# A change to a kernel

A Trainium2 kernel in raw Bass. Each change is traced through the code before it is run; then its result is given, and at the end why.

## The inputs

From the reference program:

~~~python
D_MODEL = 1024
BATCH = 1
SEQ = 512
DEPTH = 1
D_MIX = D_MODEL
POOL_WIDTH = D_MIX // 4
POOL_WINDOWS = (2, 4, 8, 16)
POOL_GROUP = POOL_WIDTH // len(POOL_WINDOWS)
ATT_WIDTH = D_MIX - POOL_WIDTH
HEAD_DIM = 64
N_ATT_HEADS = ATT_WIDTH // HEAD_DIM
DILATED_GROUPS = ((128, 1), (512, 4), (2048, 16))
ATT_BLOCK = 128
N_BUCKETS = 32
MAX_DISTANCE = 2048
N_EXPERTS = 32
TOP_K = 4
D_FF = D_MODEL
SWIGLU_LIMIT = 7.0
SWIGLU_ALPHA = 1.702
MOE_BLOCK = 128
RMS_EPS = 1e-5
NEG_INF = -1e30
kernel_name = 'hybrid_pool_dilated_attn_moe'
_drawn_inputs = setup_inputs
def setup_inputs(seed: int = 0) -> dict:
    key = jax.random.key(seed)
    ks = jax.random.split(key, 16)
    f32 = jnp.float32
    n_in = POOL_WIDTH + 3 * ATT_WIDTH
    nrm = lambda k, shape, scale: jax.random.normal(k, shape, f32) * scale
    return {
        'x': jax.random.normal(ks[0], (BATCH, SEQ, D_MODEL), f32),
        'norm1_g': 1.0 + nrm(ks[1], (DEPTH, D_MODEL), 0.05),
        'w_in': nrm(ks[2], (DEPTH, D_MODEL, n_in), D_MODEL ** -0.5),
        'pool_w': nrm(ks[3], (DEPTH, len(POOL_WINDOWS), POOL_GROUP, POOL_GROUP), POOL_GROUP ** -0.5),
        'pool_scale': 1.0 + nrm(ks[4], (DEPTH, POOL_WIDTH), 0.1),
        'rel_bias': nrm(ks[5], (N_BUCKETS, N_ATT_HEADS), 0.5),
        'w_out': nrm(ks[6], (DEPTH, D_MIX, D_MODEL), D_MIX ** -0.5),
        'norm2_g': 1.0 + nrm(ks[7], (DEPTH, D_MODEL), 0.05),
        'router_w': nrm(ks[8], (DEPTH, D_MODEL, N_EXPERTS), D_MODEL ** -0.5),
        'router_b': nrm(ks[9], (DEPTH, N_EXPERTS), 0.01),
        'w_gate_up': nrm(ks[10], (DEPTH, N_EXPERTS, D_MODEL, 2 * D_FF), D_MODEL ** -0.5),
        'b_gate_up': nrm(ks[11], (DEPTH, N_EXPERTS, 2 * D_FF), 0.02),
        'w_down': nrm(ks[12], (DEPTH, N_EXPERTS, D_FF, D_MODEL), D_FF ** -0.5),
        'b_down': nrm(ks[13], (DEPTH, N_EXPERTS, D_MODEL), 0.02),
        'final_g': 1.0 + nrm(ks[14], (D_MODEL,), 0.05),
    }
def setup_inputs(seed=0):
    import zlib
    import numpy as np
    out = dict(_drawn_inputs(seed))
    spreads = {}
    factors = {'b_gate_up': 5.538, 'b_down': 6.299}
    for name, (base, spread) in spreads.items():
        noise = np.random.default_rng([zlib.crc32(name.encode()), seed]).standard_normal(out[name].shape)
        drawn = base * np.exp(spread * noise) if base else spread * noise
        out[name] = __import__('jax').numpy.asarray(drawn.astype(out[name].dtype))
    for name, factor in factors.items():
        out[name] = (out[name] * factor).astype(out[name].dtype)
    return out
~~~

## The kernel

This version passes the check below. Parts that the changes do not touch are left out, as marked.

~~~python
import math
from contextlib import ExitStack
import concourse.bass as bass
import numpy as np
from concourse import mybir
F32 = mybir.dt.float32
F16 = mybir.dt.float16
I32 = mybir.dt.int32
U32 = mybir.dt.uint32
ALU = mybir.AluOpType
ACT = mybir.ActivationFunctionType
AX = mybir.AxisListType
P = 128
D = 1024
S = 512
TT = S // P
KT = D // P
# ... lines 18 to 27 left out
E = 32
# ... lines 29 to 34 left out
CH = 32
# ... lines 36 to 41 left out
UNIT = 2048
RING = 18
MIX_RING = 12
MIXR = KT * S + 64
# ... lines 46 to 58 left out
SOON = 2
# ... lines 60 to 64 left out
C_ID, C_TRI, C_ONE = 0, 128, 256
# ... lines 66 to 70 left out
C_PART = 467
# ... lines 72 to 82 left out
BSPLIT = 4
BPIECE = 5 * Q // BSPLIT
BSTEP = CH // BSPLIT
# ... lines 86 to 128 left out
def program(nc, x, w_in, w_out, norm1, norm2, final_g, rel_bias, pool_w, pool_scale, router_w,
# ... lines 130 to 135 left out
    with ExitStack() as ctx:
        def sb(name, shape, dt=F32):
            return ctx.enter_context(nc.sbuf_tensor(name, shape, dt))
        def sem(name):
            return ctx.enter_context(nc.semaphore(name))
        def psum(name, banks):
            return ctx.enter_context(nc.psum_tensor(name, [P, 512 * banks], F32))
        bank01, bank2, bank3, bank4, bank56, bank7 = (psum("bank01", 2), psum("bank2", 1), psum("bank3", 1),
                                                      psum("bank4", 1), psum("bank56", 2), psum("bank7", 1))
        bank = [bank01[:, 0:512], bank01[:, 512:1024], bank2, bank3, bank4, bank56[:, 0:512], bank56[:, 512:1024], bank7]
# ... lines 146 to 149 left out
        hT = sb("hT", [P, KT, S])
        mixr = arena[:, MIX_RING * UNIT:MIX_RING * UNIT + MIXR]
        mixT = mixr[:, 0:KT * S].rearrange("p (k s) -> p k s", k=KT)
        gain = sb("gain", [P, D])
        cst = sb("cst", [P, C_END])
        rw = sb("rw", [P, KT, E + 1])
        bias_row = sb("bias_row", [P, BPIECE])
        rb = sb("rb", [P, E])
        relb = sb("relb", [BUCKETS + 1, HEADS])
        pw = sb("pw", [P, 2, PG])
        pscale = sb("pscale", [P, 2])
        work = arena[:, MIX_RING * UNIT + MIXR:]
        warm = hT[:, KT - 1, :]
        ident = cst[:, C_ID:C_ID + P]
        tri_c = cst[:, C_TRI:C_TRI + P]
        ones = cst[:, C_ONE:C_ONE + P]
        st = sb("st", [P, 96])
        ssq, rstd = st[:, 0:4], st[:, 4:8]
        neg_max, row_sum, row_inv = st[:, 8:10], st[:, 10:12], st[:, 12:14]
        row_max = st[:, 14:16]
        eps = st[:, 16:17]
        gates, gsum, ginv = st[:, 20:36], st[:, 36:40], st[:, 40:44]
        lacking = st[:, 56:57]
        job_r, job_p, keep_s = st[:, 44:48], st[:, 48:48 + LISTS], st[:, 52:52 + LISTS]
        qk = work[:, 0:2048].rearrange("p (b w s) -> p b w s", b=2, w=2)
        v = work[:, 2048:5120].rearrange("p (t c) -> p t c", t=TT)
        prob = work[:, 5120:7680].rearrange("p (h n) -> p h n", h=2)
        probT = work[:, 7680:10240].rearrange("p (h n) -> p h n", h=2)
        btab = work[:, 10240:12288].rearrange("p (b h n) -> p b h n", b=2, h=2)
        hbuf = work[:, 5120:7168].rearrange("p (b d) -> p b d", b=2)
        sq_junk = work[:, 7680:8704]
        r_sb = work[0:HEADS, 8704:8704 + RLEN]
        sel_sb = work[0:BUCKETS + 1, 9344:9344 + RLEN]
# ... lines 183 to 188 stand in the diff
        topi = work[:, o + 160:o + 192].bitcast(U32).rearrange("p (t k) -> p t k", t=TT)
        topf = work[:, o + 192:o + 224].rearrange("p (t k) -> p t k", t=TT)
        sorting = work[:, o + 288:o + 288 + 2 * TT * TOPK]
        pairwise = work[:, o + 224:o + 224 + TT * TOPK * TOPK].rearrange("p (t j k) -> p t j k", t=TT, j=TOPK)
        chose = work[:, o + 224:o + 736].rearrange("p (t k e) -> p t k e", t=TT, k=TOPK)
        mask = work[:, o + 736:o + 800].bitcast(F16).rearrange("p (t e) -> p t e", t=TT)
        tri16 = work[:, 11568:11632].bitcast(F16)
        ones16 = work[:, 11632:11696].bitcast(F16)
        rank = work[:, o + 864:o + 992].rearrange("p (t e) -> p t e", t=TT)
        pos4 = work[:, o + 992:o + 1120].rearrange("p (t e) -> p t e", t=TT)
        cnt = work[:, o + 1120:o + 1152]
        nblk = work[:, o + 1152:o + 1184]
        tmp32 = work[:, o + 1184:o + 1216]
        blk_end = work[:, o + 1216:o + 1248]
        before = work[:, o + 1248:o + 1280]
        jcol = work[:, o + 1280:o + 1296]
        jdiag = work[:, 11696:11696 + ROWS * JOBS_MAX]
        over = work[:, o + 1296:o + 1296 + E * (BLOCKS - 1)].rearrange("p (e b) -> p e b", e=E)
        jobs_f = work[:, 9824:9824 + ROWS * JOBS_MAX].rearrange("p (r n) -> p r n", r=ROWS)
        jobs_i = sb("jobs_i", [P, ROWS, JOBS_MAX], I32)
        njobs_i = sb("njobs_i", [P, 8], I32)
        ahead = sb("ahead", [16, 2, 4])
        gu = work[:, 8128:9152].rearrange("p (b n) -> p b n", b=2)
        sg = work[:, 11568:12080].rearrange("p (b n) -> p b n", b=2)
        bt = gain[:, 0:4 * Q]
        bt_third = hT[:, 3, Q:2 * Q]
        act_q = [hT[:, 1, Q:2 * Q], work[:, 9152:9152 + Q]]
        yb_pair = hT[:, 6, :]
        yb_third = hT[:, 7, 0:Q]
        final_gain = ring[:, MIX_RING, 0:D]
# ... lines 219 to 229 left out
        hot = work[:, 10240:10240 + TT * LISTS * P // 2].bitcast(F16).rearrange("p (t n) -> p t n", t=TT)
        slot = work[:, 11264:11264 + LISTS * P // 2].bitcast(F16)
        pcol = work[:, 11520:11528].bitcast(F16)[:, 0:3 * TT].rearrange("p (t n) -> p t n", t=TT)
        idx_t = work[:, 11536:11536 + 2 * LISTS].rearrange("p (c n) -> p c n", c=LISTS)
        idx_g = work[:, 11552:11552 + NCH].bitcast(U32)
        idx_s = work[:, 11560:11560 + 2].bitcast(U32)
        xg = hT[:, 0:2, :].rearrange("p a (c n) -> p (a c) n", c=2)
        xT = hT[:, 2:4, :].rearrange("p a (c n) -> p (a c) n", c=2)
        aT_pair = hT[:, 4, :].rearrange("p (k c s) -> p k c s", k=KT, c=2)
        aT_third = hT[:, 5, 0:Q].rearrange("p (k s) -> p k s", k=KT)
# ... lines 240 to 245 left out
        ssq_done = sem("ssq_done")
        sqrt_done = sem("sqrt_done")
        router_scaled = sem("router_scaled")
        h_done = sem("h_done")
        tr_done = sem("tr_done")
        tr_act = sem("tr_act")
        tr_dve = sem("tr_dve")
        relb_one = sem("relb_one")
        r_mm, r_copied, r_out = sem("r_mm"), sem("r_copied"), sem("r_out")
        bt_in = [sem(f"bt_in{b}") for b in range(2)]
        proj_done = sem("proj_done")
        proj_act = sem("proj_act")
        u_pad = sem("u_pad")
        pooled = sem("pooled")
        poolmm = sem("poolmm")
        pool_out = sem("pool_out")
        score_done = sem("score_done")
        score_read = sem("score_read")
        negmax_done = sem("negmax_done")
        exp_done = sem("exp_done")
        inv_done = sem("inv_done")
        norm_done = sem("norm_done")
        pt_done = sem("pt_done")
        pt_dve, pt_act = sem("pt_dve"), sem("pt_act")
        pv_done = sem("pv_done")
        att_out = sem("att_out")
        op_done = sem("op_done")
        op_half, x2_half = sem("op_half"), sem("x2_half")
        h2_last, half_routed = sem("h2_last"), sem("half_routed")
        warm_set = sem("warm_set")
# ... lines 276 to 281 stand in the diff
        h2_out = [sem(f"h2_out{b}") for b in range(2)]
        lg_done, lg_copied = sem("lg_done"), sem("lg_copied")
        step = sem("step")
        mask_done = sem("mask_done")
        rank_mm, cnt_mm = sem("rank_mm"), sem("cnt_mm")
        jdiag_done, jobs_mm, jobs_done = sem("jdiag_done"), sem("jobs_mm"), sem("jobs_done")
        gate_in, gate_exp = sem("gate_in"), sem("gate_exp")
        xg_zero = sem("xg_zero")
        hot_done = sem("hot_done")
        idx_mm = sem("idx_mm")
        idx_done = sem("idx_done")
        gathered_first, gathered = [sem(f"gathered_first{c}") for c in range(NCH)], sem("gathered")
        x_done = sem("x_done")
        bias_zero, bias_in, bias_spread = sem("bias_zero"), sem("bias_in"), sem("bias_spread")
        gu_done = sem("gu_done")
        gu_read = sem("gu_read")
        gate_clamped, up_clamped = sem("gate_clamped"), sem("up_clamped")
        prod_done, sig_done = sem("prod_done"), sem("sig_done")
        actq_done, act_done = sem("actq_done"), sem("act_done")
        dn_done, third_done, y_done = sem("dn_done"), sem("third_done"), sem("y_done")
        scattered = sem("scattered")
        ranks_in = [sem(f"ranks_in{k}") for k in range(TOPK - 1)]
        last_in = [sem(f"last_in{t}") for t in range(TT)]
        sum_done, fin_done, out_done = sem("sum_done"), sem("fin_done"), sem("out_done")
        tail_scaled, tail_ready, tail_done = sem("tail_scaled"), sem("tail_ready"), sem("tail_done")
        pstep = sem("pstep")
# ... lines 308 to 313 stand in the diff
        @block.sync
        def _(sp):
            def groups_before(n):
                return V_GROUPS + 2 * max(n - V_UNITS, 0)
            def load_x(t):
                sp.dma_start(xs[:, t, :], xv[t]).then_inc(x_in[t], 16)
            load_x(0)
            sp.dma_start(cst[:, :], consts).then_inc(cst_in, 16)
            load_x(1)
            for n in range(PRE):
                if n >= MIX_RING:
                    sp.wait_ge(proj_done, groups_before(n - MIX_RING + 1))
                s = mix_slot(n)
                if n < IN_UNITS:
                    src = w_in[n]
                else:
                    a = (n - IN_UNITS) * 2 * P
                    src = w_out[a:a + 2 * P, :].rearrange("(k p) n -> p k n", p=P)
                dst = ring[:, s, :] if n < IN_UNITS else ring[:, s, :].rearrange("p (k n) -> p k n", k=2)
                sp.dma_start(dst, src).then_inc(mix_full[s], 16)
                if n < 2:
                    load_x(2 + n)
                if n == V_UNITS:
                    for dst, src in ((relb[0:BUCKETS, :], rel_bias), (sel_sb, selector), (rw[:, :, :], router_w),
                                     (rb[:, :], router_b[0].partition_broadcast(P)), (pw[:, :, :], pool_w),
                                     (pscale[:, :], pool_scale)):
                        sp.dma_start(dst, src).then_inc(small_in, 16)
            def ring_slot(half, u):
                return u + JOB_UNITS if half and u < HALF else u
            def wait_read(job, u, low=None):
                if u + 2 == KT:
                    sp.wait_ge(gu_done, low + AHEAD)
                elif u + 2 == JOB_UNITS:
# ... lines 347 to 413 left out
            last = more * 2 + 1
# ... lines 415 to 422 left out
            load_part(expert(last), last, 1, late, more * 2, counted(last))
# ... lines 424 to 443 left out
        def _(pe):
# ... lines 445 to 450 left out
            def transposes(src, groups, parts=range(2)):
                for g in parts:
                    if groups >= 2:
                        pe.wait_ge(tr_act if g == 0 else tr_dve, groups // 2)
                    for k in range(4):
                        mm = pe.transpose(bank[4 + g][:, k * P:(k + 1) * P],
                                          src[:, (4 * g + k) * P:(4 * g + k + 1) * P], ident)
# ... lines 458 to 468 left out
            def project_unit(unit):
                pe.wait_ge(mix_full[mix_slot(unit)], 16)
                for half in range(2):
                    w = ring[:, mix_slot(unit), :].rearrange("p (k n) -> p k n", k=KT)
                    b = projection_bank()
                    for k in range(KT):
                        mm = pe.matmul(b[:, :], w[:, k, half * P:(half + 1) * P], hT[:, k, :],
# ... lines 476 to 480 left out
            def project_values(t):
                pe.wait_ge(tr_act, t + 1)
                pe.wait_ge(tr_dve, t + 1)
                for g, units in enumerate((range(2), range(2, V_UNITS))):
                    b = projection_bank()
                    for n, unit in enumerate(units):
# ... lines 487 to 489 left out
                        for k in range(KT):
                            mm = pe.matmul(b[:, n * 256:(n + 1) * 256], hT[:, k, t * P:(t + 1) * P], w[:, k, :],
# ... lines 492 to 506 left out
            def flip(pr, i):
# ... lines 508 to 512 left out
                for h in range(2):
                    for kb in range(i + 1):
                        a = (tri(i) + kb) * P
                        mm = pe.transpose(bank[4 + h][:, kb * P:(kb + 1) * P], prob[:, h, a:a + P], ident)
# ... lines 517 to 531 left out
            def project_out(t, n, ks):
                b = bank[2 * (t % 2) + n][:, :]
                for k in ks:
                    s = mix_slot(IN_UNITS + k // 2)
                    if t == 0 and n == 0 and k % 2 == 0:
                        pe.wait_ge(mix_full[s], 16 * ((IN_UNITS + k // 2) // MIX_RING + 1))
                    c = (k % 2) * D + n * 512
                    mm = pe.matmul(b, mixT[:, k, t * P:(t + 1) * P], ring[:, s, c:c + 512],
                                   start=(k == 0), stop=(k == KT - 1))
                    if n == 1 and k == KT - 1:
                        mm.then_inc(op_done, 1)
                    elif t == TT - 1 and n == 0 and k == KT - 1:
                        mm.then_inc(op_half, 1)
                    elif t == TT - 1 and n == 1 and k % 2 == 1:
                        mm.then_inc(out_used, 1)
            def first_tile_parts():
# ... lines 548 to 550 left out
                for u in range(2 * (KT - 2)):
# ... lines 552 to 554 left out
                    project_out(0, n, range(k, k + 1))
                    if u % 3 == 2:
                        yield
            def second_tile_parts():
                pe.wait_ge(score_read, TT * PAIRS)
                for k in range(KT - 2):
                    for n in range(2):
                        project_out(1, n, range(k, k + 1))
# ... lines 563 to 565 left out
                for tile in range(2):
                    for n in range(2):
                        project_out(tile, n, range(KT - 2, KT - 1))
# ... lines 569 to 584 left out
                    ahead = project_unit(5 + it)
                else:
                    ahead = second_tile_parts() if it == PAIRS else first_tile_parts()
                for i in range(TT):
                    if it < PAIRS:
                        next(ahead)
                    if it >= 1:
                        flip(it - 1, i)
                    if it == PAIRS:
                        next(ahead)
                    if it < PAIRS:
                        if i == 0:
                            pe.wait_ge(proj_act, V_GROUPS + 2 + 2 + 2 * it)
                        scores(it, i)
                    if it >= 1:
                        values(it - 1, i)
                for _ in ahead:
                    pass
                if it in (1, 2):
                    m = it - 1
                    if m == 0:
                        pe.wait_ge(pooled, 4)
                    else:
                        pe.wait_ge(pool_out, 1)
                    for g in range(2):
                        r = slice(g * PG, (g + 1) * PG)
                        mm = pe.matmul(bank[7][r, :], pw[r, m, :], pa[r, m, 8:8 + S], start=True, stop=True)
                    mm.then_inc(poolmm, 1)
            def keep_warm(n, cols=512):
                for _ in range(n):
                    pe.matmul(bank[5][:, 0:cols], ident, cst[:, 0:cols], start=True, stop=True)
# ... lines 616 to 636 stand in the diff
            pe.wait_ge(pt_act, TT * PAIRS)
            for n in range(2):
                project_out(0, n, range(KT - 1, KT))
            for n in range(2):
                project_out(1, n, range(KT - 1, KT))
            pe.wait_ge(x2_done, 1)
            project_out(2, 0, range(KT))
            flip_h2(0)
# ... lines 645 to 650 stand in the diff
                    for u in range(t + 1):
                        mm = pe.matmul(b[:, t * E:(t + 1) * E], tri16 if u == t else ones16, mask[:, u, :],
                                       start=(u == 0), stop=(u == t))
                return mm
            def counts(tiles, b):
# ... lines 656 to 689 stand in the diff
                    for t in range(TT):
                        mm = pe.matmul(bank[7][:, 4 * c:4 * c + 3], hot[:, t, c * P:(c + 1) * P], pcol[:, t, :],
                                       start=(t == 0), stop=(t == TT - 1))
                mm.then_inc(idx_mm, 1)
            def job_table():
                pe.wait_ge(jdiag_done, 1)
                pe.matmul(bank[6][:, 0:ROWS * JOBS_MAX], ones, jdiag, start=True, stop=True).then_inc(jobs_mm, 1)
            def soon_gates(ks):
                for k in ks:
                    if k % 2 == 0:
                        pe.wait_ge(two_full[k // 2], 16)
                    w = ring[:, k, :].rearrange("p (g n) -> p g n", g=2)
                    for j in range(4):
                        pe.matmul(bank[0][j * CH:(j + 1) * CH, :].rearrange("p (g n) -> p g n", g=2),
                                  xT[:, 0, k * CH:(k + 1) * CH], w[:, :, j * Q:(j + 1) * Q],
                                  start=(k == 0), stop=False, tile_position=(0, j * CH))
            pe.wait_ge(x_first, 1)
            soon_gates(range(0, 3))
            pe.wait_ge(mask_done, TT)
            ranks(range(SOON, TT), bank[4]).then_inc(rank_mm, 1)
            counts(TT, bank[1][:, 0:E]).then_inc(cnt_mm, 1)
            soon_gates(range(3, 4))
            indices(0)
            soon_gates(range(4, KT - 1))
            pe.wait_ge(first_done, 1)
            first_chunks = pe.value_load(njobs_i[0:1, 7:8], min_val=LEAST, max_val=NCH)
            keep_warm(4)
            def run_job(job, half, chunks, low, first=False):
                full = job * 16 + 16
                def unit(u):
                    return ring[:, u + JOB_UNITS if half and u < HALF else u, :]
                def gate_step(c, k, freed=None):
                    w = unit(k).rearrange("p (g n) -> p g n", g=2)
                    for j in range(4):
                        mm = pe.matmul(bank[c][j * CH:(j + 1) * CH, :].rearrange("p (g n) -> p g n", g=2),
                                       xT[:, c, k * CH:(k + 1) * CH], w[:, :, j * Q:(j + 1) * Q],
                                       start=(k == 0), stop=(k == KT - 1), tile_position=(0, j * CH))
                    if k == KT - 1:
                        mm.then_inc(gu_done, 1)
                    elif freed or (c == 0 and freed is None):
# ... lines 730 to 735 left out
                def down_third(k):
                    w = unit(KT + k // 2)[:, (k % 2) * D:(k % 2 + 1) * D]
                    for j in range(4):
                        mm = pe.matmul(bank[4][j * CH:(j + 1) * CH, 0:Q], aT_third[:, k, :], w[:, j * Q:(j + 1) * Q],
                                       start=(k == 0), stop=(k == KT - 1), tile_position=(0, j * CH))
                    if k == KT - 1:
                        mm.then_inc(dn_done, 1)
                def down_pair(k):
                    w = unit(KT + k // 2)[:, (k % 2) * D:(k % 2 + 1) * D]
                    for g in range(2):
                        mm = pe.matmul(bank[3][g * 2 * CH:(g + 1) * 2 * CH, :],
                                       aT_pair[:, k].rearrange("p c s -> p (c s)"), w[:, g * 2 * Q:(g + 1) * 2 * Q],
                                       start=(k == 0), stop=(k == KT - 1), tile_position=(0, g * 2 * CH))
# ... lines 749 to 763 left out
                def gate_units(ks):
                    for k in ks:
# ... lines 766 to 805 left out
            def tail_part(t, by, rows, first, last):
                for a in range(2):
                    c = slice(a * D // 2, (a + 1) * D // 2)
                    mm = pe.matmul(tail[t][:, c], by, rows[:, c], start=first, stop=last)
                return mm
            pe.wait_ge(tail_scaled, 1)
            for n, t in enumerate(tail):
                pe.wait_ge(tail_ready, n + 1)
                tail_part(t, ident, xs[:, t, :], True, False)
# ... lines 815 to 822 left out
        def _(act):
# ... lines 824 to 832 left out
            def copy_h(t):
                act.wait_ge(tr_done, 2 * t + 1)
                act.activation(hT[:, 0:4, t * P:(t + 1) * P], bank[4][:, :].rearrange("p (k s) -> p k s", k=4),
                               ACT.Copy).then_inc(tr_act, 1)
# ... lines 837 to 846 left out
            def copy_group(dst, width, scale=1.0):
# ... lines 848 to 850 left out
                act.activation(dst, bank[n % 2][:, 0:width], ACT.Copy, scale=scale).then_inc(proj_act, 1)
# ... lines 852 to 865 left out
            for it in range(PAIRS + 1):
                for i in range(TT):
                    if it + 1 < PAIRS and i == 1:
                        copy_q(it + 1)
                    if it + 1 < PAIRS and i == 3:
                        copy_k(it + 1)
                    if it >= 1:
                        n = TT * (it - 1) + i
                        act.wait_ge(pt_done, n + 1)
                        a = tri(i) * P
                        act.activation(probT[:, 1, a:a + (i + 1) * P], bank[5][:, 0:(i + 1) * P], ACT.Copy)\
                            .then_inc(pt_act, 1)
                    if it < PAIRS:
                        n = TT * it + i
                        act.wait_ge(negmax_done, n + 1)
                        a = tri(i) * P
                        for h in range(2):
                            pv = prob[:, h, a:a + (i + 1) * P]
                            act.activation(pv, pv, ACT.Exp, bias=neg_max[:, h:h + 1],
                                           accum_out=row_sum[:, h:h + 1]).then_inc(exp_done, 1)
                if it in (1, 2):
                    act.wait_ge(poolmm, it)
                    act.activation(mixT[:, it - 1, :], bank[7][:, :], ACT.Copy, scale=pscale[:, it - 1:it])\
                        .then_inc(pool_out, 1)
                if it >= 1:
                    act.wait_ge(pv_done, it)
                    act.activation(mixT[:, 1 + it, :], bank[6][:, :], ACT.Copy).then_inc(att_out, 1)
            def copy_h2(t):
                act.wait_ge(tr_done, 2 * (TT + t) + 1)
                act.activation(hT[:, 0:4, t * P:(t + 1) * P], bank[4][:, :].rearrange("p (k s) -> p k s", k=4),
                               ACT.Copy).then_inc(tr_act, 1)
            def sum_squares2(t):
                act.wait_ge(x2_done, t + 1)
                act.wait_ge(ssq_done, TT + t)
# ... lines 900 to 913 stand in the diff
            act.wait_ge(bias_zero, 1)
            load_bias(0)
            act.wait_ge(gate_in, 1)
            act.activation(gates, gates, ACT.Exp).then_inc(gate_exp, 1)
            act.wait_ge(jobs_done, 2)
            njobs = act.value_load(njobs_i[0:1, 1:2], min_val=E, max_val=JOBS_MAX - 2)
            with act.Fori(0, njobs) as job:
                e = act.value_load(jobs_i[0:1, 0, bass.ds(job + 1, 1)], min_val=0, max_val=E - 1)
                chunks = act.value_load(jobs_i[0:1, 2, bass.ds(job, 1)], min_val=LEAST, max_val=NCH)
                low = act.value_load(jobs_i[0:1, 3, bass.ds(job + 1, 1)], min_val=4, max_val=COUNT_MAX)
                def sigmoid(c):
                    act.wait_ge(gate_clamped, low + (AHEAD - c))
                    act.activation(sg[:, c % 2, :], gu[:, c % 2, 0:Q], ACT.Sigmoid, scale=ALPHA)\
                        .then_inc(sig_done, 1)
                act.wait_ge(bias_spread, job + 1)
                load_bias(e)
                with act.If(chunks > 2):
                    sigmoid(2)
                sigmoid(1)
                sigmoid(0)
            total = act.value_load(jobs_i[0:1, 3, bass.ds(njobs, 1)], min_val=4, max_val=COUNT_MAX)
            act.wait_ge(bias_in, njobs * 16 + 16)
            act.wait_ge(gu_done, total + AHEAD)
            act.dma_start(final_gain, final_g.partition_broadcast(P)).then_inc(gain_in, 16)
            act.activation(st[:, 18:19], eps, ACT.Sqrt).then_inc(table_in, 1)
            for t in range(TT):
                if t in tail:
                    act.wait_ge(tail_done, t - 1)
                else:
                    act.wait_ge(sum_done, t + 1)
# ... lines 944 to 948 left out
        def _(pool):
            steps = [0]
            def link(ins):
                ins.then_inc(pstep, 1)
                steps[0] += 1
                pool.wait_ge(pstep, steps[0])
# ... lines 955 to 999 left out
            soon_token = pool.to_reg(SOON * P * 4 - 1)
# ... lines 1001 to 1007 left out
            pool.wait_ge(lg_done, SOON)
            pool.memset(xg[:, 0, :], 0.0).then_inc(early_zero, 1)
            for n in range(SOON):
                pool.wait_ge(h2_out[n], 16)
            pool.wait_ge(early_zero, 1)
            pool.wait_ge(early_idx, 1)
            pool.indirect_dma_start(xg[:, 0, :], None, h2_rows[0:SOON * P * 4, :],
# ... lines 1015 to 1047 left out
        def _(dve):
            steps = [0]
            def link(ins):
                ins.then_inc(step, 1)
                steps[0] += 1
                dve.wait_ge(step, steps[0])
# ... lines 1054 to 1067 left out
            def copy_h(t, phase):
                dve.wait_ge(tr_done, 2 * (phase * TT + t + 1))
                dve.tensor_copy(hT[:, 4:8, t * P:(t + 1) * P], bank[5][:, :].rearrange("p (k s) -> p k s", k=4))\
                    .then_inc(tr_dve, 1)
# ... lines 1072 to 1086 left out
                    dve.wait_ge(norm_done, 2 * n)
                dve.reciprocal(row_inv, row_sum).then_inc(inv_done, 1)
            for it in range(PAIRS + 1):
                for i in range(TT):
                    n = TT * it + i
                    if 0 < n <= TT * PAIRS:
                        invert(n - 1)
                    if it >= 1:
                        dve.wait_ge(pt_done, TT * (it - 1) + i + 1)
                        a = tri(i) * P
                        dve.tensor_copy(probT[:, 0, a:a + (i + 1) * P], bank[4][:, 0:(i + 1) * P])\
                            .then_inc(pt_dve, 1)
                    if it < PAIRS:
                        dve.wait_ge(score_done, n + 1)
                        if i == 0:
                            dve.wait_ge(bt_in[it % 2], 16 * (it // 2 + 1))
                        a = tri(i) * P
                        for h in range(2):
                            ins = dve.tensor_tensor_reduce(prob[:, h, a:a + (i + 1) * P], bank[2 + h][:, 0:(i + 1) * P],
                                                           btab[:, it % 2, h, 0:(i + 1) * P][:, ::-1], 1.0, -3e38,
                                                           ALU.add, ALU.max, row_max[:, h:h + 1])
                        ins.then_inc(score_read, 1)
                        dve.wait_ge(score_read, n + 1)
                        dve.tensor_scalar(neg_max, row_max, -1.0, None, ALU.mult).then_inc(negmax_done, 1)
            iota = cst[:, C_IOTA:C_IOTA + E]
            tok = cst[:, C_TOK:C_TOK + TT * TOPK].rearrange("p (t k) -> p t k", t=TT)
            for c in range(NCH):
                entry = cst[:, C_SLOT + c * CH:C_SLOT + (c + 1) * CH].unsqueeze(1)
                link(dve.tensor_copy(slot.rearrange("p (c j s) -> p c j s", c=LISTS, j=4)[:, c],
                                     entry.broadcast_to([P, 4, CH])))
                if c < 2:
# ... lines 1118 to 1134 stand in the diff
                    ins = dve.tensor_tensor(part, bank[2 * (t % 2) + n][:, :], part, ALU.add)
                    if n == 1:
                        ins.then_inc(x2_done, 1)
                    elif last:
                        ins.then_inc(x2_half, 1)
            def norm2(t):
                dve.wait_ge(sqrt_done, TT + t + 1)
                link(dve.reciprocal(rstd[:, t:t + 1], rstd[:, t:t + 1]))
                if t == 0:
                    dve.wait_ge(gain_in, 32)
                norm(t, 1)
            def choose_top(t):
                dve.wait_ge(lg_done, t + 1)
                dve.scalar_tensor_tensor(logits[:, t, :], logit_bank(t), rstd[:, t:t + 1], rb[:, :],
                                         ALU.mult, ALU.add).then_inc(lg_copied, 1)
                dve.wait_ge(lg_copied, t + 1)
                link(dve.max(top[:, t, :], logits[:, t, :]))
                link(dve.max_index(topi[:, t, :], top[:, t, :], logits[:, t, :]))
            def choose_mask(t, n=1):
                shape = [P, n, TOPK, E]
                link(dve.tensor_tensor(chose[:, t:t + n], iota.unsqueeze(1).unsqueeze(1).broadcast_to(shape),
                                       topi[:, t:t + n, 0:TOPK].unsqueeze(3).broadcast_to(shape), ALU.is_equal))
                by_expert = chose[:, t:t + n].rearrange("p t k e -> p t e k")
                with nc.allow_low_precision(reason="sums of one 1 at the most"):
                    dve.tensor_reduce(mask[:, t:t + n, :], by_expert, AX.X, ALU.add).then_inc(mask_done, n)
            def choose_place(t):
                dve.wait_ge(mask_done, t + 1)
                link(dve.tensor_tensor_scan(pos4[:, t, :], ones[:, 0:E], mask[:, t, :], -1.0, ALU.mult, ALU.add))
                link(dve.tensor_scalar(pos4[:, t, :], pos4[:, t, :], 4.0, tok[:, t, 0:1], ALU.mult, ALU.add))
            def choose(t):
                choose_top(t)
                choose_mask(t)
                choose_place(t)
# ... lines 1168 to 1189 left out
                link(dve.tensor_scalar(job_r[:, a:b], rank[:, a:b, 0], back, float(FAR), ALU.subtract, ALU.add))
                dve.tensor_copy(pcol[:, a:b, 1], pos4[:, a:b, 0])
                for t in range(a, b):
                    ins = dve.tensor_scalar(hot[:, t, :], slot, job_r[:, t:t + 1], None, ALU.is_equal)
                ins.then_inc(done, 1)
            def flip_x(c, done=None):
                ins = dve.transpose(xT[:, c, :], xg[:, c, :].rearrange("p (i k) -> p k i", k=KT))
                if done is not None:
                    ins.then_inc(done, 1)
            def flip_first(c):
                dve.wait_ge(gathered_first[c], 16)
                flip_x(c, x_first)
            residual(0)
            norm2(0)
            residual(1)
            copy_h(0, 1)
            norm2(1)
            residual(2)
            copy_h(1, 1)
            norm2(2)
            choose(0)
            choose(1)
            dve.wait_ge(early_ranked, 1)
            rank_tiles(0, SOON, bank[1])
            first_columns(0, SOON, 0.0, early_hot)
            link(dve.tensor_scalar(lacking, bank[1][:, SOON * E:SOON * E + 1], float(CH), 0.0, ALU.subtract, ALU.min))
            copy_h(2, 1)
            dve.wait_ge(early_mm, 1)
            link(dve.tensor_copy(job_p[:, 0:1], bank[6][:, P + 2:P + 3]))
            link(dve.scalar_tensor_tensor(idx_t[:, 0, 0:1], job_p[:, 0:1], float(-SKIP), bank[6][:, P:P + 1],
# ... lines 1220 to 1234 stand in the diff
            dve.wait_ge(cnt_mm, 1)
            link(dve.tensor_copy(cnt, bank[1][:, 0:E]))
            link(dve.tensor_tensor(cnt[:, 0:1], cnt[:, 0:1], lacking, ALU.subtract))
            dve.tensor_scalar(rank[:, SOON:TT, 0], rank[:, SOON:TT, 0], lacking, None, ALU.subtract)
            dve.tensor_scalar(njobs_i[:, 7:8], cnt[:, 0:1], float(LEAST * CH), float(LEAST), ALU.is_gt, ALU.add)\
                .then_inc(first_done, 1)
            job_rows(0, link)
            shape = [P, E, BLOCKS - 1]
            link(dve.tensor_tensor(over, cnt.unsqueeze(2).broadcast_to(shape),
                                   cst[:, C_LIMITS:C_LIMITS + BLOCKS - 1].unsqueeze(1).broadcast_to(shape), ALU.is_gt))
            link(dve.tensor_reduce(nblk, over, AX.X, ALU.add))
            link(dve.tensor_tensor(nblk, nblk, cst[:, C_LATER:C_LATER + E], ALU.add))
            link(dve.tensor_tensor_scan(blk_end, ones[:, 0:E], nblk, 0.0, ALU.mult, ALU.add))
            part = cst[:, C_PART:C_PART + 1]
            link(dve.tensor_scalar(before, blk_end, part, 0.0, ALU.is_le, ALU.add, accum_out=jcol[:, 0:1]))
            link(dve.tensor_tensor_reduce(tmp32, before, nblk, 1.0, 0.0, ALU.mult, ALU.add, jcol[:, 1:2]))
            link(dve.tensor_scalar(jcol[:, 0:1], jcol[:, 0:1], float(E - 1), cst[:, C_FIRST:C_FIRST + 1],
                                   ALU.min, ALU.add))
            link(dve.tensor_scalar(tmp32, iota, jcol[:, 0:1], None, ALU.is_equal))
            link(dve.tensor_tensor_reduce(tmp32, tmp32, cnt, 1.0, 0.0, ALU.mult, ALU.add, jcol[:, 2:3]))
            flip_first(1)
            link(dve.tensor_scalar(jcol[:, 3:4], jcol[:, 1:2], part, float(-JT), ALU.subtract, ALU.mult))
            link(dve.tensor_scalar(jcol[:, 6:7], jcol[:, 0:1], 2.0, float(JT), ALU.is_lt, ALU.mult))
            link(dve.tensor_scalar(jcol[:, 3:4], jcol[:, 3:4], jcol[:, 6:7], 0.0, ALU.add, ALU.max))
            link(dve.tensor_tensor(jcol[:, 4:5], jcol[:, 2:3], jcol[:, 3:4], ALU.subtract))
            link(dve.tensor_scalar(jcol[:, 5:6], jcol[:, 4:5], float(LEAST * CH), float(LEAST), ALU.is_gt, ALU.add))
            flip_first(2)
            before_j, after_j = cst[:, C_BEFORE:C_BEFORE + JOBS_MAX], cst[:, C_AFTER:C_AFTER + JOBS_MAX]
            for n, (sums, col) in enumerate(((ident[:, 0:JOBS_MAX], 0), (ident[:, 0:JOBS_MAX], 3),
                                             (ident[:, 0:JOBS_MAX], 5), (before_j, 5), (after_j, 5))):
# ... lines 1265 to 1291 left out
            link(dve.tensor_reduce(place, pairwise, AX.X, ALU.add))
# ... lines 1293 to 1295 left out
            dve.tensor_reduce(gv, pairwise, AX.X, ALU.add).then_inc(gate_in, 1)
# ... lines 1297 to 1299 left out
            def begin_job(job, link_job):
# ... lines 1301 to 1305 left out
                last = [(BSPLIT - 1) * BSTEP] * CH
                dve.stream_shuffle(bt[:, 4 * Q - (BPIECE - Q):], bias_row[:, 0:BPIECE - Q], last)
                dve.stream_shuffle(bt_third, bias_row[:, BPIECE - Q:], last).then_inc(bias_spread, 1)
# ... lines 1309 to 1380 left out
            link_end(dve.tensor_reduce(gsum, gv, AX.X, ALU.add))
# ... lines 1382 to 1389 left out
            for t in tail:
                for k in range(1, TOPK):
                    ins = dve.tensor_scalar(tail_diag(t, k), ident, gv[:, t, k:k + 1], None, ALU.mult)
# ... lines 1393 to 1415 left out
def kernel(x, norm1_g, w_in, pool_w, pool_scale, rel_bias, w_out, norm2_g, router_w, router_b,
# ... lines 1417 to 1426 left out
    units = np.stack([u.reshape(KT, P, 256).transpose(1, 0, 2).reshape(P, UNIT) for u in units])
# ... lines 1428 to 1452 left out
~~~

## The check

Each version is built for the chip and then run in the instruction-level simulator with its race detector on. The run must end, and the outputs must be finite and agree with the reference within bounds. A version can fail by a data race, a semaphore race, a deadlock, NaN or inf, wrong values, a read of memory that it has not written, or a refusal by the build. The simulator fills memory that was never written with NaN and refuses most reads of bytes that still belong to an earlier tile. The race detector takes semaphore waits and drains, with what follows from them, as order. Queue order serves between TensorE's matmuls and transposes, except in the row-tile case below; on another engine it does not order a compute instruction's write after an earlier compute instruction's read, whatever the distance. It also counts as data races, when nothing orders them, two engines on one PSUM bank and 32-partition quadrant, reads included; two matmuls from different row tiles of one tiling mode into one bank and quadrant; and two Pool instructions in which different Q7 cores both read or both write the same 16 partitions, the cores being counted from each operand's start partition. A wait on an engine's compute instruction covers its earlier compute instructions. Most reads of SBUF or PSUM bytes last written under another tensor's name are refused, padding included.

## Change 1, to the kernel above

~~~diff
--- before.py
+++ after.py
@@ -183,6 +183,8 @@
         pa = mixr[:, 1024:1024 + 1040].rearrange("p (m s) -> p m s", m=2)
         pb = mixr[:, 2064:2064 + 1040].rearrange("p (m s) -> p m s", m=2)
         pc = mixr[:, 3104:3104 + 1040].rearrange("p (m s) -> p m s", m=2)
+        part = work[:, 7168:7168 + 2 * P].rearrange("p (b s) -> p b s", b=2)
+        stack = work[:, 7424:7424 + E]
         o = 8704
         logits = work[:, o:o + 128].rearrange("p (t e) -> p t e", t=TT)
         top = work[:, o + 128:o + 160].rearrange("p (t k) -> p t k", t=TT)
@@ -276,6 +278,7 @@
         early_ranked, early_hot, early_mm, early_idx = (sem("early_ranked"), sem("early_hot"), sem("early_mm"),
                                                         sem("early_idx"))
         early_zero = sem("early_zero")
+        route_done, part_copied = sem("route_done"), sem("part_copied")
         first_done, x_first = sem("first_done"), sem("x_first")
         out_used = sem("out_used")
         x2_done = sem("x2_done")
@@ -308,6 +311,8 @@
         waited_sp, waited_pool, waited_dve = sem("waited_sp"), sem("waited_pool"), sem("waited_dve")
         def logit_bank(t):
             return bank[6][:, t * E:(t + 1) * E] if t < TT - 1 else bank[7][:, 0:E]
+        def part_bank(t):
+            return bank[7][:, P:2 * P] if t < TT - 1 else bank[1][:, 2 * P:3 * P]
         def mix_slot(n):
             return (n + MIX_RING - IN_UNITS + KT) % MIX_RING
         block = ctx.enter_context(nc.Block())
@@ -616,21 +621,23 @@
             def flip_h2(t):
                 pe.wait_ge(x2_done, t + 1)
                 transposes(xs[:, t, :], 2 * (TT + t))
-            def route(t, ks=range(KT)):
-                if ks[0] == 0:
-                    pe.wait_ge(tr_act, TT + t + 1)
-                    pe.wait_ge(tr_dve, TT + t + 1)
-                    if t == 0:
-                        pe.wait_ge(router_scaled, 1)
-                    elif t < TT - 1:
-                        pe.wait_ge(lg_copied, t)
-                for k in ks:
-                    mm = pe.matmul(logit_bank(t), hT[:, k, t * P:(t + 1) * P], rw[:, k, 0:E],
-                                   start=(k == 0), stop=(k == KT - 1))
+            def route(t):
+                pe.wait_ge(tr_act, TT + t + 1)
+                pe.wait_ge(tr_dve, TT + t + 1)
+                if t == 0:
+                    pe.wait_ge(router_scaled, 1)
+                for k in range(KT):
+                    j = k % 4
+                    mm = pe.matmul(part_bank(t)[j * E:(j + 1) * E, :], rw[:, k, 0:E], hT[:, k, t * P:(t + 1) * P],
+                                   start=(k < 4), stop=(k >= 4), tile_position=(0, j * E))
                     if t == TT - 1 and k == KT // 2 - 1:
                         mm.then_inc(half_routed, 1)
-                if k == KT - 1:
-                    mm.then_inc(lg_done, 1)
+                mm.then_inc(route_done, 1)
+            def merge(t):
+                pe.wait_ge(part_copied, t + 1)
+                if 0 < t < TT - 1:
+                    pe.wait_ge(lg_copied, t)
+                pe.matmul(logit_bank(t), part[:, t % 2, :], stack, start=True, stop=True).then_inc(lg_done, 1)
             pe.wait_ge(pool_out, 2)
             pe.wait_ge(att_out, PAIRS)
             pe.wait_ge(pt_dve, TT * PAIRS)
@@ -645,6 +652,7 @@
             project_out(2, 1, range(KT))
             route(0)
             flip_h2(1)
+            merge(0)
             pe.wait_ge(x2_done, 2)
             def ranks(tiles, b):
                 for t in tiles:
@@ -656,34 +664,43 @@
                 for t in range(tiles):
                     mm = pe.matmul(b, ones16, mask[:, t, :], start=(t == 0), stop=(t == tiles - 1))
                 return mm
-            def out_step(k):
+            last = TT - 1
+            def out_step(k, n):
+                project_out(last, n, range(k, k + 1))
+            for k in range(2):
                 for n in range(2):
-                    project_out(3, n, range(k, k + 1))
-            out_step(0)
-            out_step(1)
+                    out_step(k, n)
             route(1)
-            out_step(2)
+            out_step(2, 0)
+            merge(1)
+            out_step(2, 1)
+            flip_h2(2)
+            out_step(3, 0)
+            out_step(3, 1)
             pe.wait_ge(mask_done, SOON)
             pe.wait_ge(x2_done, SOON + 1)
             ranks(range(SOON), bank[1])
             counts(SOON, bank[1][:, SOON * E:(SOON + 1) * E]).then_inc(early_ranked, 1)
-            flip_h2(2)
-            out_step(3)
-            last = TT - 1
+            for k in range(KT // 2, KT - 2):
+                out_step(k, 0)
             pe.wait_ge(early_hot, 1)
             for t in range(SOON):
                 mm = pe.matmul(bank[6][:, P:P + 3], hot[:, t, 0:P], pcol[:, t, :], start=(t == 0), stop=(t == SOON - 1))
             mm.then_inc(early_mm, 1)
-            project_out(last, 0, range(KT // 2, KT))
-            project_out(last, 1, range(KT // 2, KT - 1))
+            for k in range(KT - 2, KT):
+                out_step(k, 0)
+            route(2)
+            out_step(KT // 2, 1)
+            merge(2)
+            out_step(KT // 2 + 1, 1)
+            out_step(KT // 2 + 2, 1)
             pe.wait_ge(x2_half, 1)
             transposes(xs[:, last, :], 2 * (TT + last), range(1))
-            project_out(last, 1, range(KT - 1, KT))
-            route(2, range(KT // 2))
+            out_step(KT - 1, 1)
             pe.wait_ge(x2_done, TT)
             transposes(xs[:, last, :], 2 * (TT + last), range(1, 2))
-            route(2, range(KT // 2, KT))
             route(last)
+            merge(last)
             def indices(job):
                 pe.wait_ge(hot_done, job + 1)
                 for c in range(LISTS):
@@ -900,14 +917,21 @@
                 square(xs[:, t, :], TT + t)
                 act.wait_ge(ssq_done, TT + t + 1)
                 root(TT + t, 1)
+            def copy_part(t):
+                act.wait_ge(route_done, t + 1)
+                act.activation(part[:, t % 2, :], part_bank(t), ACT.Copy).then_inc(part_copied, 1)
             sum_squares2(0)
             sum_squares2(1)
             copy_h2(0)
+            copy_part(0)
             sum_squares2(2)
             copy_h2(1)
+            copy_part(1)
             copy_h2(2)
+            copy_part(2)
             copy_h2(3)
             sum_squares2(3)
+            copy_part(3)
             def load_bias(e):
                 act.dma_start(bias_row[0:P:BSTEP, :], biases[bass.ds(e * 4 * BSPLIT, 4 * BSPLIT), :])\
                     .then_inc(bias_in, 16)
@@ -1118,17 +1142,18 @@
                     link(dve.tensor_copy(slot.rearrange("p (l g c s) -> p l g c s", l=LISTS, g=2, c=2)[:, PAIR, :, c],
                                          entry.broadcast_to([P, 2, CH])))
             dve.wait_ge(small_in, 16 * 6)
+            link(dve.tensor_reduce(stack, ident.rearrange("p (j e) -> p e j", e=E), AX.X, ALU.add))
             dve.tensor_tensor(rw[:, :, 0:E], rw[:, :, 0:E], rw[:, :, E:E + 1].broadcast_to([P, KT, E]), ALU.mult)\
                 .then_inc(router_scaled, 1)
             dve.tensor_copy(tri16, tri_c)
             link(dve.tensor_copy(ones16, ones))
             link(dve.tensor_copy(pcol[:, :, 0], cst[:, C_TOK4:C_TOK4 + TT]))
             link(dve.tensor_scalar(pcol[:, :, 2], cst[:, C_TOK4:C_TOK4 + TT], 0.0, 1.0, ALU.mult, ALU.add))
-            def residual(t):
+            def residual(t, parts=range(2)):
                 last = t == TT - 1
                 if not last:
                     dve.wait_ge(op_done, t + 1)
-                for n in range(2):
+                for n in parts:
                     if last:
                         dve.wait_ge(op_done if n else op_half, t + 1 if n else 1)
                     part = xs[:, t, n * 512:(n + 1) * 512]
@@ -1220,15 +1245,13 @@
                                           ALU.mult, ALU.add))
             dve.tensor_scalar(idx_g[:, 0:1], idx_t[:, 0, 0:1], cst[:, C_SKIPJ:C_SKIPJ + 1], None, ALU.add)\
                 .then_inc(early_idx, 1)
-            residual(3)
+            residual(3, range(1))
+            choose(2)
+            residual(3, range(1, 2))
             flip_first(0)
             copy_h(3, 1)
             norm2(3)
-            choose_top(2)
-            choose_top(3)
-            choose_mask(2, 2)
-            choose_place(2)
-            choose_place(3)
+            choose(3)
             dve.wait_ge(rank_mm, 1)
             rank_tiles(SOON, TT, bank[4])
             first_columns(SOON, TT, lacking, hot_done)
~~~

### Trace

1. Hunks in order.
- Views: `part` is work 7168:7424, two slots of 128; `stack` is work 7424:7456.
- Semaphores `route_done` and `part_copied`. `part_bank(t)` is bank 7 columns 128:256 for t = 0..2, bank 1 columns 256:384 for t = 3.
- PE `route`: four column tiles into `part_bank`; new `merge` into `logit_bank` (bank 6 columns 0:96, or bank 7 columns 0:32), raising `lg_done`.
- PE schedule: `merge(0)`, and a new order of `out_step`, `flip_h2`, `route`, `merge`.
- ACT: `copy_part(t)`, PSUM to `part`.
- DVE: `stack` built by a reduce; `residual` takes parts; `choose(2)` between the halves of `residual(3)`; `choose(3)` after `norm2(3)`.

2. Views: do the new columns collide with attention data? `prob` spans work 5120:7680. `part` is prob h=1 columns 768:1024 and `stack` its columns 1024:1056, which the i=3 flips read. DVE writes `stack` after the attention loop, whose last trip waits `pt_done` for the last flip. ACT waits the same in its own loop. `hbuf` ends at 7168 and `sq_junk` starts at 7680. These are views of the same arena, so the name rule holds.

3. Name shadowing: `part = xs[...]` is local to `residual`, and `part = cst[...]` local to the DVE function. PE's `merge` and ACT's `copy_part` take the outer view. The printed lines close this.

4. Does the new `route` compute the logits? For k = 0..3 each matmul has start=True in its own quadrant j = k; k = 4..7 accumulate into quadrants 0..3. The Trainium skill's PSUM page says a first matmul clears bits per bank and quadrant, so the four groups stay apart. Output partition j*32+e, column s, holds two k terms. `stack` is ident viewed as "p e j" and summed over j, so stack[p, e] = 1 where p % 32 = e. The merge is part.T @ stack: [128 tokens, 32 experts], all k summed. All column tiles share one row tile. `stack` precedes `router_scaled` on DVE, which `route(0)` waits for.

5. Parity slots and bank 7. `route(1)` follows `merge(0)`, which waited `part_copied` >= 1, so ACT's read of bank 7 is over. `route(2)` follows `merge(1)` with >= 2. For the `part` slot: `copy_part(2)` overwrites slot 0; it waits `route_done` 3, and that covers the earlier PE `merge(0)`. `copy_part(3)` follows `merge(1)` likewise.

6. Bank 1 for t = 3: DVE reads ranks and `lacking` there. `route(last)` follows `pe.wait_ge(x2_done, TT)`, raised by the second half of `residual(3)`, later on DVE than those reads. `counts(TT, bank[1])` follows `merge(3)`, hence `part_copied` 4. No overlap.

7. Deadlock, first trips. `merge(1)` waits `lg_copied` 1, so DVE must reach `choose(0)`. Before it stand `residual(2)` (op_done 3, issued), `copy_h(1, 1)` (flip_h2(1), issued) and `norm2(2)` (ACT's `sum_squares2(2)`, needing `x2_done` 3 and the earlier `copy_part(0)`). All are fed by work before `merge(1)`. `choose(1)` then needs `merge(1)`, available once `choose(0)` has read its logits.

8. Deadlock, later trips. `early_ranked` needs `mask_done` 2, from choose(0) and choose(1). `copy_h(2, 1)` needs flip_h2(2), now issued before. `early_mm` needs `early_hot`, raised earlier. `residual(3, range(1))` needs `op_half`, raised at k = 7, n = 0 before `route(2)`. `choose(2)` needs `merge(2)`, which needs `lg_copied` 2 and `part_copied` 3; none depends on the residual. No cycle is found.

9. Bank 6 around `merge(2)`. PE writes bank 6 columns 128:131 and raises `early_mm`. DVE then runs `dve.wait_ge(early_mm, 1)`, `tensor_copy(job_p[:, 0:1], bank[6][:, P + 2:P + 3])` and a `scalar_tensor_tensor` reading `bank[6][:, P:P + 1]`. `merge(2)` writes bank 6 columns 64:96 on all 128 partitions. Same bank, same four quadrants: what orders the DVE reads before that write?

10. PE's waits from `early_mm` to `merge(2)`, each with its producer:
- `out_step(6, 0)`, `out_step(7, 0)`, `out_step(4, 1)`: `project_out` waits only for t == 0.
- `route(2)`: `tr_act` >= 7 comes from ACT `copy_h2(2)`; `tr_dve` >= 7 from DVE `copy_h(2, 1)`, which stands immediately before `dve.wait_ge(early_mm, 1)`, hence before both reads.
- `merge(2)`: `part_copied` >= 3 comes from ACT `copy_part(2)`, fed by `route_done` 3 and ACT's earlier work, whose DVE inputs are `x2_done` 3 at most here. `lg_copied` >= 2 comes from `choose(1)`, earlier still.
None is raised by DVE after the bank 6 reads.

11. Does something in the removed code give that order? The old first write of `route(2)` into bank 6 came after `pe.wait_ge(x2_half, 1)`. `x2_half` is raised in `residual(3)`, after the linked reads and `early_idx`. In the new order that wait stands after `merge(2)`, `out_step(5, 1)` and `out_step(6, 1)`. The cover has gone from the bank 6 write.

12. Could disjoint columns excuse it? The PSUM page says a TensorE write and a VectorE read in one bank and quadrant collide whatever the columns, and the check counts such a pair. The distance through `route(2)`, ACT's copy and one `out_step` is only time, not a wait.

13. A remaining place: ring slot 17 spans work 6080:8128 and so covers `part` and `stack`. The waits before that slot's weight load are among the left-out SP lines, so nothing is concluded.

14. Weighing. Arithmetic, operands and the semaphore graph hold. The pair DVE read of bank 6 against PE `merge(2)` write is unordered on every schedule, because no chain of waits joins them. The forecast is a data race report on PSUM bank 6.

Verdict before the run: it fails with a data race (chance of passing: 4 in 100).

### Result

The version failed with a data race.

~~~text
PsumBankConflict: PSUM bank conflict (core 0): PE WRITE(bank56) and the earlier DVE READ(bank56) both use PSUM bank 6, partitions 0-31, and nothing orders them: the earlier instruction is DVE instruction #233 and engine PE is only synchronized with DVE instructions through #231.
Prior Instruction I-3863 : DVE TensorScalarPtr wait:S[step]>=30 out=[dt.float32@arena_set+40272:[[41024, 128], [1, 1]]] in=[dt.float32@st_set+48:[[96, 128], [1, 1]], -16384, dt.float32@bank56_set+640:[[1024, 128], [1, 1]]] op0=AluOpType.mult reverse0=False op1=AluOpType.add reverse1=False apply_transpose=False is_tensor_scalar_addr=False is_scalar_tensor_tensor=True is_tensor_tensor_scan=False negate_second_output=False  update:S[step]++1
Current Instruction I-1837 :  PE Matmult wait:S[lg_copied]>=2 out=[dt.float32@bank56_set+576:[[1024, 128], [1, 32]]] in=[dt.float32@arena_set+36160:[[41024, 128], [1, 32]], dt.float32@arena_set+35904:[[41024, 128], [1, 128]]] start_tensor_calc=True stop_tensor_calc=True tile_size=(128, 128) tile_position=(0, 0)  update:S[lg_done]++1
~~~

## Trying a fix

Steps 9 to 12 found it. PE I-1837 is `merge(2)`, bank56+576, bank 6 column 64; DVE #233, I-3863, reads +640, column 128. `lg_copied` >= 2 is older, and PE knows DVE only through #231. `early_idx`, raised after both linked reads, must precede `merge(2)`.

~~~diff
--- before.py
+++ after.py
@@ -692,4 +692,5 @@
             route(2)
             out_step(KT // 2, 1)
+            pe.wait_ge(early_idx, 1)
             merge(2)
             out_step(KT // 2 + 1, 1)
~~~

`early_idx` comes from a DVE instruction after both bank 6 reads, so its wait covers them. It needs `early_mm`, which PE raises earlier, and nothing from `merge(2)`, so no cycle arises; the Pool wait keeps its count. The other printed bank handovers hold. The remaining risk is step 13: a weight load into ring slot 17 may overlap `part` and `stack` before `merge(last)`, under left-out SP waits. Chance of passing: 77 in 100.

The patched version passed the check.

The run confirms that `pe.wait_ge(early_idx, 1)` cures the bank 6 race without a deadlock, and no second fault showed; the patched version was not run on a chip. The wait also covers the DVE write of `idx_g[:, 0:1]`, one instruction past the reads. What it gives up is a possible overlap of `merge(2)` with those DVE instructions; the change stays whole.

## Why change 1 failed

The deciding rule, one PSUM bank and quadrant whatever the columns, stands in the check and in the Trainium skill's PSUM page. By that page an overlap on a chip raises `PSUM_COLLISION` and mostly corrupts the read. How often the timing would overlap is not run. Before the change, `pe.wait_ge(x2_half, 1)` stood ahead of the first bank 6 write of `route(2)` and protected both reads.

The trace in hindsight. The verdict before the run was right, and by the real cause. Steps 9 to 12 decided it and hold.

Step 13 left ring slot 17 open on unprinted SP lines. The patched version keeps `part` and `stack` where they are, so the check finds no fault there. The same pass bears out steps 4 to 8 for the simulator: the column tiles, the slot reuse, bank 1 and the absence of a deadlock. It settles nothing about a chip.

To carry over. When a TensorE write is moved ahead of a wait that stood before it, list for its whole PSUM bank and quadrants the other engines' latest reads and writes, other columns included, and find for each a remaining wait, or a chain of waits, that orders it before the moved write.
